# Start-up order of constant loads, constant building and engine waits in the mixer block, with placement of convolution taps and gated-norm steps

A Trainium2 kernel in raw Bass, reviewed for correctness before it was run.

## The reference

~~~python
import jax, jax.numpy as jnp
from jax import lax
import numpy as np
D_MODEL = 1024
BATCH = 1
SEQ = 2048
DEPTH = 1
D_MIX = D_MODEL
GLA_HEADS = 4
GLA_DV = 128
GLA_DK = 64
GLA_KEY = GLA_HEADS * GLA_DK
GLA_VAL = GLA_HEADS * GLA_DV
GATE_RANK = 16
GATE_TAU = 16.0
CHUNK = 64
CONV_CH = D_MIX - GLA_VAL
CONV_GROUPS = 8
CONV_W = 31
D_FF = 4 * D_MODEL
EPS = 1e-6
OFF_Q = 0
OFF_K = OFF_Q + GLA_KEY
OFF_V = OFF_K + GLA_KEY
OFF_G = OFF_V + GLA_VAL
OFF_A = OFF_G + GLA_VAL
OFF_C = OFF_A + GATE_RANK
D_IN = OFF_C + 2 * CONV_CH
kernel_name = "hybrid_gla_conformer_conv_block"
def rmsnorm(x, g):
    xf = x.astype(jnp.float32)
    y = xf * lax.rsqrt(jnp.mean(xf * xf, axis=-1, keepdims=True) + EPS)
    return (y * g.astype(jnp.float32)).astype(x.dtype)
def gla_chunked(q, k, v, log_a):
    B, S, H, DK = q.shape
    DV = v.shape[-1]
    nc = S // CHUNK
    def to_chunks(t):
        return t.astype(jnp.float32).reshape(B, nc, CHUNK, H, t.shape[-1]).transpose(1, 0, 3, 2, 4)
    qc, kc, vc, ac = map(to_chunks, (q, k, v, log_a))
    bc = jnp.cumsum(ac, axis=3)
    causal = jnp.tril(jnp.ones((CHUNK, CHUNK), dtype=bool))
    def step(state, inp):
        qi, ki, vi, bi = inp
        o_inter = jnp.einsum('bhcd,bhde->bhce', qi * jnp.exp(bi), state)
        diff = bi[:, :, :, None, :] - bi[:, :, None, :, :]
        decay = jnp.exp(jnp.where(causal[:, :, None], diff, -jnp.inf))
        scores = jnp.einsum('bhid,bhjd,bhijd->bhij', qi, ki, decay)
        o_intra = jnp.einsum('bhij,bhje->bhie', scores, vi)
        b_last = bi[:, :, -1, :]
        k_dec = ki * jnp.exp(b_last[:, :, None, :] - bi)
        new_state = jnp.exp(b_last)[..., None] * state + jnp.einsum('bhcd,bhce->bhde', k_dec, vi)
        return new_state, o_inter + o_intra
    s0 = jnp.zeros((B, H, DK, DV), jnp.float32)
    _, o = lax.scan(step, s0, (qc, kc, vc, bc))
    return o.transpose(1, 0, 3, 2, 4).reshape(B, S, H, DV).astype(v.dtype)
def causal_depthwise_conv(u, w, b):
    u_pad = jnp.pad(u, ((0, 0), (CONV_W - 1, 0), (0, 0)))
    y = lax.conv_general_dilated(
        u_pad, w[:, None, :].astype(u.dtype), window_strides=(1,), padding='VALID',
        dimension_numbers=('NWC', 'WIO', 'NWC'), feature_group_count=u.shape[-1])
    return y + b.astype(u.dtype)
def channel_group_norm(u, g, b):
    B, S, C = u.shape
    uf = u.astype(jnp.float32).reshape(B, S, CONV_GROUPS, C // CONV_GROUPS)
    mu = jnp.mean(uf, axis=-1, keepdims=True)
    var = jnp.mean(jnp.square(uf - mu), axis=-1, keepdims=True)
    y = ((uf - mu) * lax.rsqrt(var + EPS)).reshape(B, S, C)
    return (y * g.astype(jnp.float32) + b.astype(jnp.float32)).astype(u.dtype)
def setup_inputs(seed: int = 0) -> dict:
    key = jax.random.key(seed)
    ks = jax.random.split(key, 16)
    f32 = jnp.float32
    nrm = lambda k, shape, s: jax.random.normal(k, shape, f32) * s
    return {
        "x": jax.random.normal(ks[0], (BATCH, SEQ, D_MODEL), f32),
        "norm1_g": 1.0 + nrm(ks[1], (DEPTH, D_MODEL), 0.02),
        "w_in": nrm(ks[2], (DEPTH, D_MODEL, D_IN), D_MODEL ** -0.5),
        "w_gate_up": nrm(ks[3], (DEPTH, GATE_RANK, GLA_KEY), GATE_RANK ** -0.5),
        "b_gate": nrm(ks[4], (DEPTH, GLA_KEY), 0.1),
        "gla_norm_g": 1.0 + nrm(ks[5], (DEPTH, GLA_DV), 0.02),
        "conv_w": nrm(ks[6], (DEPTH, CONV_W, CONV_CH), CONV_W ** -0.5),
        "conv_b": nrm(ks[7], (DEPTH, CONV_CH), 0.02),
        "conv_norm_g": 1.0 + nrm(ks[8], (DEPTH, CONV_CH), 0.02),
        "conv_norm_b": nrm(ks[9], (DEPTH, CONV_CH), 0.02),
        "w_out": nrm(ks[10], (DEPTH, D_MIX, D_MODEL), D_MIX ** -0.5),
        "norm2_g": 1.0 + nrm(ks[11], (DEPTH, D_MODEL), 0.02),
        "w_mlp_in": nrm(ks[12], (DEPTH, D_MODEL, D_FF), D_MODEL ** -0.5),
        "w_mlp_out": nrm(ks[13], (DEPTH, D_FF, D_MODEL), D_FF ** -0.5),
        "final_norm_g": 1.0 + nrm(ks[14], (D_MODEL,), 0.02),
    }
def reference(x, norm1_g, w_in, w_gate_up, b_gate, gla_norm_g, conv_w, conv_b,
              conv_norm_g, conv_norm_b, w_out, norm2_g, w_mlp_in, w_mlp_out,
              final_norm_g):
    B, S, _ = x.shape
    h = x
    for l in range(DEPTH):
        xn = rmsnorm(h, norm1_g[l])
        proj = jnp.einsum('bsd,de->bse', xn, w_in[l])
        q = proj[..., OFF_Q:OFF_K].reshape(B, S, GLA_HEADS, GLA_DK) * (GLA_DK ** -0.5)
        k = proj[..., OFF_K:OFF_V].reshape(B, S, GLA_HEADS, GLA_DK)
        v = proj[..., OFF_V:OFF_G].reshape(B, S, GLA_HEADS, GLA_DV)
        g = proj[..., OFF_G:OFF_A]
        z = proj[..., OFF_A:OFF_C]
        a_logit = jnp.einsum('bsr,rk->bsk', z, w_gate_up[l]) + b_gate[l]
        log_a = (jax.nn.log_sigmoid(a_logit.astype(jnp.float32)) / GATE_TAU).reshape(B, S, GLA_HEADS, GLA_DK)
        o_gla = gla_chunked(q, k, v, log_a)
        o_gla = rmsnorm(o_gla, gla_norm_g[l]).reshape(B, S, GLA_VAL) * jax.nn.silu(g)
        c_in = proj[..., OFF_C:OFF_C + CONV_CH]
        c_gate = proj[..., OFF_C + CONV_CH:D_IN]
        u = c_in * jax.nn.sigmoid(c_gate)
        u = causal_depthwise_conv(u, conv_w[l], conv_b[l])
        o_conv = jax.nn.silu(channel_group_norm(u, conv_norm_g[l], conv_norm_b[l]))
        mixed = jnp.concatenate([o_gla, o_conv], axis=-1)
        h = h + jnp.einsum('bse,ed->bsd', mixed, w_out[l])
        hn = rmsnorm(h, norm2_g[l])
        ff = jnp.square(jax.nn.relu(jnp.einsum('bsd,df->bsf', hn, w_mlp_in[l])))
        h = h + jnp.einsum('bsf,fd->bsd', ff, w_mlp_out[l])
    return rmsnorm(h, final_norm_g)
_drawn_inputs = setup_inputs
def setup_inputs(seed=0):
    import zlib
    import numpy as np
    out = dict(_drawn_inputs(seed))
    spreads = {}
    factors = {'norm1_g': 2.837,
     'b_gate': 3.227,
     'gla_norm_g': 6.154,
     'conv_b': 12.181,
     'conv_norm_g': 46.253,
     'conv_norm_b': 46.171,
     'norm2_g': 9.822,
     'final_norm_g': 8.237}
    for name, (base, spread) in spreads.items():
        noise = np.random.default_rng([zlib.crc32(name.encode()), seed]).standard_normal(out[name].shape)
        drawn = base * np.exp(spread * noise) if base else spread * noise
        out[name] = __import__('jax').numpy.asarray(drawn.astype(out[name].dtype))
    for name, factor in factors.items():
        out[name] = (out[name] * factor).astype(out[name].dtype)
    return out
~~~

## The kernel before

This version passed the check below.

Parts that the change does not touch are left out, as marked.

~~~python
from contextlib import ExitStack
import concourse.bass as bass
from concourse import mybir
F32 = mybir.dt.float32
F32R = mybir.dt.float32r
BF16 = mybir.dt.bfloat16
I32 = mybir.dt.int32
ALU = mybir.AluOpType
ACT = mybir.ActivationFunctionType
P = 128
D_MODEL = 1024
SEQ = 2048
HEADS = 4
DV = 128
DK = 64
KEY = HEADS * DK
VAL = HEADS * DV
RANK = 16
TAU = 16.0
CONV_CH = D_MODEL - VAL
CONV_GROUP = CONV_CH // 8
TAPS = 31
HALO = TAPS - 1
D_FF = 4 * D_MODEL
EPS = 1e-6
OFF_Q = 0
OFF_K = OFF_Q + KEY
OFF_V = OFF_K + KEY
OFF_G = OFF_V + VAL
OFF_A = OFF_G + VAL
OFF_C = OFF_A + RANK
KT = D_MODEL // P
BLK = 512
NB = SEQ // BLK
TT = BLK // P
CT = CONV_CH // P
PAIRS = HEADS // 2
LEVELS = [64, 32, 16, 8, 4, 2, 1]
NL = len(LEVELS)
NE = NL + 2
UNIT = 512
STAGES = 4
SLOTS = 4
CONV_UNITS = 2 * 2 * CT
FRONT_UNITS = CONV_UNITS + 2 * (KEY // P) * 2 + KT + 2 * HEADS
OUT_UNITS = 2 * KT
BLOCK_UNITS = FRONT_UNITS + OUT_UNITS
OUT_END = BLOCK_UNITS - CONV_UNITS
HALF = 1024
NH = SEQ // HALF
HT = HALF // P
FC = 256
FT = FC // P
HN = 2 * FT
NF = D_FF // FC
def three_products(nc, out, w_hi, w_lo, x_hi, x_lo, first, last):
    nc.tensor.matmul(out, w_hi, x_hi, start=first, stop=False)
    nc.tensor.matmul(out, w_hi, x_lo, start=False, stop=False)
    return nc.tensor.matmul(out, w_lo, x_hi, start=False, stop=last)
def block_steps(mix, nxt):
# ... lines 61 to 122 left out
    cn += [("cn_rstd",)] + [("cn_mixed", j) for j in range(CT)]
    cn_units = CN_UNITS if nxt else [0.2] * len(cn)
    events += [(taps_end + u, e) for u, e in zip(cn_units, cn)]
    events.sort(key=lambda e: e[0])
    at = fill[0][2]
    filled = []
    for f in fill:
        while events and len(f) == 4 and events[0][0] <= at:
            filled.append(events.pop(0)[1])
        filled.append(f)
        if len(f) == 4:
            at += f[3]
    s += filled + [e for _, e in events]
    todo, steps, left = EARLY_TAPS, [], taps_end
    early_from = end - 2 * EARLY_STEPS
    for f in s:
        steps.append(f)
        if len(f) == 4:
            last = f[2] + f[3]
            if last <= taps_end:
                n = EARLY_TAPS + (ALL_TAPS - EARLY_TAPS) * last // left - todo
                if n > 0:
                    steps.append(("taps", todo, n))
                    todo += n
            elif last > early_from:
                n = EARLY_TAPS // EARLY_STEPS
                steps.append(("early_taps", (last - early_from) // 2 * n - n, n))
    assert todo == ALL_TAPS
    return steps
def first_steps():
    s = []
# ... lines 154 to 159 left out
def last_steps(end):
# ... lines 161 to 169 left out
    s = [(("gn_mixed", h), NB) for h in range(HEADS)] + [(("res_load", 0), NB)]
    for k in range(HEADS):
        s += [cn[k], out[0, k]]
    s += cn[HEADS:] + [(("res_load", 1), NB)] + [out[1, k] for k in range(HEADS)]
    for half in range(2):
        s += [out[half, k] for k in range(HEADS, KT)]
        s += [(("out_done", half, out[half, KT - 1][0][2]), NB), (("store", half), NB)]
    return end[:i], s
EARLY_STEPS = 2
EARLY_TAPS = 16
ALL_TAPS = TAPS * CT
DECAY0_AT = [0, 1, 2]
GN_AT = [4, 6]
DECAYED_AT = 3
V_GLA = 16
GLA_SPAN = 8
GLA_SPAN_SHORT = 5.5
GN_UNITS = [0.5, 2, 3.6]
CN_UNITS = [2, 4, 5, 6, 7, 8, 9, 11, 13]
def mixer_block(nc, x, norm1_g, w_in, w_gate_up, b_gate, gla_norm_g, conv_w, conv_b,
                conv_norm_g, conv_norm_b, w_out, h_dram):
    with ExitStack() as ctx:
        def sb(name, shape, dt=F32):
            return ctx.enter_context(nc.sbuf_tensor(name, shape, dt))
        def sem(name):
            return ctx.enter_context(nc.semaphore(name))
        x_nat = sb("x_nat", [P, 2, D_MODEL])
        g1_row = sb("g1_row", [P, D_MODEL])
        ssq = sb("ssq", [P, TT])
        rstd = sb("rstd", [P, TT])
# ... lines 200 to 239 left out
        k_endT = sb("k_endT", [P, PAIRS, P])
        probs = sb("probs", [P, HEADS, P])
        state = sb("state", [P, HEADS, DV])
        lvl_mask = sb("lvl_mask", [P, NL, P // 2])
        ident = sb("ident", [P, P])
        mean_dv = sb("mean_dv", [P, P])
        mean_grp = sb("mean_grp", [P, P])
        cw_col = sb("cw_col", [P, CT, TAPS])
        cb_col = sb("cb_col", [P, CT])
        cg_col = sb("cg_col", [P, CT])
        cnb_col = sb("cnb_col", [P, CT])
        gn_col = sb("gn_col", [P, 1])
        acc = ctx.enter_context(nc.psum_tensor("acc", [P, 8, 512], F32))
        consts_ld = sem("consts_ld")
        made = sem("made")
        w_ld = [sem(f"w_ld{i}") for i in range(STAGES)]
        w_hi_ok = sem("w_hi_ok")
        w_lo_ok = sem("w_lo_ok")
        w_used = sem("w_used")
        wz_ok = sem("wz_ok")
        x_ld = [sem(f"x_ld{i}") for i in range(2)]
        x_ssq = sem("x_ssq")
        x_rstd = sem("x_rstd")
        x_norm = sem("x_norm")
        xt_pe = sem("xt_pe")
        xt_hi_ok = sem("xt_hi_ok")
# ... lines 266 to 302 left out
        FIRST = first_steps()
        START = block_steps(False, True)
        BODY = block_steps(True, True)
        END, LAST = last_steps(block_steps(True, False))
        def base(b):
            if isinstance(b, int) and b <= 0:
                return 0 if b < 0 else CONV_UNITS
# ... lines 310 to 322 left out
        LAST_UNIT = NB * BLOCK_UNITS
        assert all(n % STAGES == 0 for n in (CONV_UNITS, FRONT_UNITS, OUT_UNITS))
        LOWS = 2 * TT
        def first(b):
            return isinstance(b, int) and b <= 0
        def out_bank(b, half, t):
            return (LAST_OUT_BANK if last(b) else OUT_BANK)[half][t]
        def last(b):
            return isinstance(b, int) and b == NB
        def res(m, half):
# ... lines 333 to 352 left out
        STREAMS = [sources(steps) for steps in (FIRST, START, BODY, END, [s for s, _ in LAST])]
        assert [len(u) for u in STREAMS] == [CONV_UNITS, FRONT_UNITS, BLOCK_UNITS, OUT_END, OUT_UNITS]
        @block.sync
        def _(sp):
            def load(n, src, before):
                if before is not None:
                    sp.wait_ge(w_lo_ok, before)
                dst = w_raw[:, n % STAGES, :]
                if len(src.shape) == 3:
                    dst = dst.rearrange("p (k e) -> p k e", e=P)
                sp.dma_start(dst, src).then_inc(w_ld[n % STAGES], 16)
            def load_ahead(b, i):
                n = i + SLOTS + STAGES
# ... lines 366 to 372 left out
                load(n, src, base(b) + n - STAGES + 1)
            def x_load(b, t):
                if not (isinstance(b, int) and b == 0 and t < 2):
                    sp.wait_ge(xt_pe, b * 2 * TT + 2 * (t - 1))
                if isinstance(b, int):
                    src = x_t[:, b * TT + t, :]
                else:
                    src = x_t[:, bass.ds(b * TT + t, 1), :].rearrange("p a d -> p (a d)")
                sp.dma_start(x_nat[:, t % 2, :], src).then_inc(x_ld[t % 2], 16)
            def tok(ap, b, half):
                if isinstance(b, int):
                    return ap[:, b * TT:b * TT + TT, half * 512:half * 512 + 512]
                return ap[:, bass.ds(b * TT, TT), half * 512:half * 512 + 512]
            def res_load(m, half):
                if last(m + 1):
                    sp.wait_ge(*((gn_lo, NB * HEADS) if half == 0 else (cn_f, NB * CT)))
                elif half == 0:
                    sp.wait_ge(cn_f, (m + 1) * CT)
                    sp.wait_ge(x_ssq, NB * TT if isinstance(m, int) else (m + 3) * TT)
                else:
                    sp.wait_ge(h_st, (m * 2 + half + 1) * 16)
                sp.dma_start(res(m, half)[:, :, :], tok(x_t, m, half)).then_inc(res_ld[half], 16)
            def h_store(m, half):
                sp.wait_ge(sum_ok, m * LOWS + (half + 1) * TT)
                sp.dma_start(tok(h_t, m, half), res(m, half)[:, :, :]).then_inc(h_st, 16)
            for t in range(2):
                x_load(0, t)
            sp.dma_start(g1_row[:, :], norm1_g.partition_broadcast(P)).then_inc(consts_ld, 16)
            sp.dma_start(wz_raw[:, :, :], w_in_t[:, :, OFF_A:OFF_A + RANK]).then_inc(consts_ld, 16)
            for r in range(2):
                sp.dma_start(w_up[r * RANK:(r + 1) * RANK, :], w_gate_up).then_inc(consts_ld, 16)
            for dst, src in ((bg_col, b_gate), (cb_col, conv_b), (cg_col, conv_norm_g), (cnb_col, conv_norm_b)):
                sp.dma_start(dst[:, :], src).then_inc(consts_ld, 16)
            sp.dma_start(gn_col[:, :], gla_norm_g).then_inc(h_st, 16)
            sp.dma_start(cw_col[:, :, :], conv_w).then_inc(consts_ld, 16)
            def do(step, b):
                name = step[0]
                if name in ("conv_gate", "conv_in", "qk", "g", "v", "out"):
                    for i in range(step[3]):
                        load_ahead(b, step[2] + i)
                elif name == "x_load":
                    x_load(b + 1, step[1])
                elif name == "res_load":
                    res_load(b - 1, step[1])
                elif name == "store":
                    h_store(b - 1, step[1])
            for n in range(STAGES):
                load(n, STREAMS[0][n], None)
            for t in range(2, TT):
                x_load(0, t)
            for n in range(STAGES, STAGES + SLOTS):
                load(n, STREAMS[0][n], n - STAGES + 1)
            run(sp, do)
            sp.wait_ge(h_st, (NB * 2 + 1) * 16)
        @block.gpsimd
        def _(pool):
            n_made = [0]
            def mk(ins):
                n_made[0] += 1
                ins.then_inc(made, 1)
            mk(nc.gpsimd.memset(neg_half[:, :], -0.5))
            mk(nc.gpsimd.memset(eps_col[:, :], EPS))
            mk(nc.gpsimd.memset(inv_d[:, :], 1.0 / D_MODEL))
            mk(nc.gpsimd.memset(one_col[:, :], 1.0))
            mk(nc.gpsimd.memset(ident[:, :], 0.0))
            mk(nc.gpsimd.memset(mean_dv[:, :], 1.0 / DV))
            mk(nc.gpsimd.memset(mean_grp[:, :], 0.0))
            mk(nc.gpsimd.memset(lvl_mask[:, :, :], 1.0))
            mk(nc.gpsimd.memset(ke[:, :, :, :], 0.0))
            mk(nc.gpsimd.memset(qe_head[:, :, :, :, :], 0.0))
            mk(nc.gpsimd.memset(head_cols[:, :], 0.0))
            mk(nc.gpsimd.memset(probs[:, :, :], 0.0))
            mk(nc.gpsimd.memset(state[:, :, :], 0.0))
            mk(nc.gpsimd.memset(u_sb[:, :, BLK:BLK + HALO], 0.0))
            pool.wait_ge(made, n_made[0])
            for i in range(2):
                mk(nc.gpsimd.memset(head_cols[i * DK:(i + 1) * DK, i:i + 1], 1.0))
            for g in range(P // CONV_GROUP):
                r = slice(g * CONV_GROUP, (g + 1) * CONV_GROUP)
                mk(nc.gpsimd.memset(mean_grp[r, r], 1.0 / CONV_GROUP))
                pool.wait_ge(made, n_made[0])
            mk(nc.gpsimd.affine_select(out=ident[:, :], in_=ident[:, :], compare_op=ALU.not_equal, fill=1.0,
                                       base=0, pattern=[[-1, P]], channel_multiplier=1))
            for lv, s in enumerate(LEVELS):
                m = lvl_mask[:, lv, :].rearrange("p (n s) -> p n s", s=s)
                n = P // (2 * s)
                mk(nc.gpsimd.affine_select(out=m, in_=m, compare_op=ALU.is_ge, fill=0.0, base=0,
                                           pattern=[[-2 * s, n], [0, s]], channel_multiplier=1))
            pool.wait_ge(made, n_made[0])
            for lv, s in enumerate(LEVELS):
                m = lvl_mask[:, lv, :].rearrange("p (n s) -> p n s", s=s)
                n = P // (2 * s)
                mk(nc.gpsimd.affine_select(out=m, in_=m, compare_op=ALU.is_ge, fill=0.0, base=s - 1,
                                           pattern=[[2 * s, n], [0, s]], channel_multiplier=-1))
            assert n_made[0] == MADE
            def split_lo(g, slot, stage):
                pool.wait_ge(w_hi_ok, g + 1)
                nc.gpsimd.tensor_tensor(w_lo[:, slot, :], w_raw[:, stage, :], w_hi[:, slot, :].bitcast(F32),
                                        ALU.subtract).then_inc(w_lo_ok, 1)
            def split_next(b, i):
                n = i + SLOTS
                if isinstance(b, int) and base(b) + n >= LAST_UNIT:
                    return
                split_lo(base(b) + n, n % SLOTS, n % STAGES)
            def x_rs(b, t):
                pool.wait_ge(x_ssq, b * TT + t + 1)
                for i, (a, const, op) in enumerate(((ssq, inv_d, ALU.mult), (rstd, eps_col, ALU.add),
                                                    (rstd, neg_half, ALU.pow))):
                    if i > 0:
                        pool.wait_ge(x_rstd, (b * TT + t) * 3 + i)
                    nc.gpsimd.tensor_tensor(rstd[:, t:t + 1], a[:, t:t + 1], const[:, :], op).then_inc(x_rstd, 1)
            def decayed_begin(b, c, t):
                pool.wait_ge(fac_ok, b * TT + c + 1)
                if c == 0:
                    pool.wait_ge(qk_ok, b * 4 + 4)
                if c > 0 or not first(b):
                    pool.wait_ge(score_pe, (b * TT + c) * PAIRS)
                    pool.wait_ge(kT_pe, b * TT + c)
                    pool.wait_ge(qe_ok, (b * TT + c) * 2)
                if c > 1:
                    pool.wait_ge(o_pe, b * TT + c - 1)
                elif not first(b):
                    pool.wait_ge(o_pe, b * TT + c - 1)
                nc.gpsimd.tensor_tensor(k_end[:, :, :], k_sb[:, :, t], fac[:, NL, :, :], ALU.mult)
                nc.gpsimd.tensor_tensor(q_in[:, c % 2, :, :], q_sb[:, :, t], fac[:, NL + 1, :, :], ALU.mult)
                nc.gpsimd.tensor_tensor(qk[:, :, :], q_sb[:, :, t], k_sb[:, :, t], ALU.mult)
            def do(step, b):
# ... lines 500 to 523 left out
                elif name == "cn_rstd":
                    for j in range(CT):
                        pool.wait_ge(cn_rs, b * CT * 2 + CT + j + 1)
                        nc.gpsimd.tensor_tensor(y_sb[:, j, :], y_sb[:, j, :], nr[:, j, :], ALU.mult).then_inc(cn_n, 1)
                elif name == "cn_mixed":
                    j = step[1]
                    pool.wait_ge(cn_sig, b * CT + j + 1)
                    pool.wait_ge(cn_aff, b * CT + j + 1)
                    nc.gpsimd.tensor_tensor(y_sb[:, j, :], y_sb[:, j, :], nr[:, j, :], ALU.mult).then_inc(cn_f, 1)
                    pool.wait_ge(cn_hi, b * CT + j + 1)
                    nc.gpsimd.tensor_tensor(mix_lo[:, HEADS + j, :], y_sb[:, j, :],
                                            mix_hi[:, HEADS + j, :].bitcast(F32), ALU.subtract).then_inc(cn_lo, 1)
                elif name == "gn_mixed":
                    m, h = b - 1, step[1]
                    pool.wait_ge(gn_n, m * HEADS + h + 1)
                    nc.gpsimd.tensor_tensor(o_sb[:, h, :], o_sb[:, h, :], silu_g[:, h, :], ALU.mult).then_inc(gn_f, 1)
                    pool.wait_ge(gn_hi, m * HEADS + h + 1)
                    nc.gpsimd.tensor_tensor(mix_lo[:, h, :], o_sb[:, h, :],
                                            mix_hi[:, h, :].bitcast(F32), ALU.subtract).then_inc(gn_lo, 1)
            for t in range(TT):
                x_rs(0, t)
            for g in range(SLOTS):
                split_lo(g, g, g)
            run(pool, do)
        @block.scalar
        def _(act):
            def split_hi(g, slot, stage, b, n):
                act.wait_ge(w_ld[stage], (stage_round(b, n) + 1) * 16)
                if not (isinstance(g, int) and g < SLOTS):
                    act.wait_ge(w_used, g - SLOTS + 1)
                nc.scalar.activation(w_hi[:, slot, :], w_raw[:, stage, :], ACT.Copy).then_inc(w_hi_ok, 1)
            def stage_round(b, n):
                if isinstance(b, int):
                    return (base(b) + n) // STAGES
                return b * (BLOCK_UNITS // STAGES) + n // STAGES
            def split_next(b, i):
                n = i + SLOTS
                if isinstance(b, int) and base(b) + n >= LAST_UNIT:
                    return
# ... lines 563 to 579 left out
            def do(step, b):
# ... lines 581 to 584 left out
                if name == "conv_gate":
                    m, j = b + 1, step[1]
                    act.wait_ge(w_used, base(b) + step[2] + 2)
                    if j >= 2:
                        act.wait_ge(u_ok, m * 2 * CT + 2 * (j - 1))
# ... lines 590 to 592 left out
                elif name == "z":
                    act.wait_ge(z_pe, b + 1)
                    act.wait_ge(u_ok, (b + 1) * 2 * CT)
                    if not first(b):
                        act.wait_ge(gate_pe, b * PAIRS)
                    nc.scalar.activation(z_sb, acc[0:2 * RANK, 0, :], ACT.Copy).then_inc(z_ok, 1)
                elif name == "gate":
                    j = step[1]
                    act.wait_ge(gate_pe, b * PAIRS + j + 1)
                    nc.scalar.activation(log1p_t[:, j, :], acc[:, 0, :], ACT.Abs,
                                         bias=bg_col[:, j:j + 1]).then_inc(gate_act, 1)
                elif name == "decay":
                    act.wait_ge(gate_act, b * 4 + 2)
                    nc.scalar.activation(log1p_t[:, :, :], log1p_t[:, :, :], ACT.Exp, scale=-1.0).then_inc(gate_act, 1)
                    act.wait_ge(gate_act, b * 4 + 3)
                    nc.scalar.activation(log1p_t[:, :, :], log1p_t[:, :, :], ACT.Ln,
                                         bias=one_col[:, :]).then_inc(gate_act, 1)
                elif name == "qk":
                    j = step[1]
                    act.wait_ge(w_used, base(b) + step[2] + 2)
                    if j == 0 and not first(b):
                        act.wait_ge(ke_ok, b * TT)
                    dst = (q_sb if j < PAIRS else k_sb)[:, j % PAIRS, :]
                    nc.scalar.activation(dst, acc[:, QK_BANK[j], :], ACT.Copy,
                                         scale=DK ** -0.5 if j < PAIRS else 1.0).then_inc(qk_ok, 1)
                elif name == "v_done":
                    if not first(b):
                        act.wait_ge(upd_pe, b * TT)
                    for t in range(TT):
                        if t < TT - 1:
                            act.wait_ge(v_pe, b * (TT - 1) + t + 1)
                        else:
                            act.wait_ge(w_used, base(b) + step[1] + 1)
                        nc.scalar.activation(v_sb[:, t, :], acc[:, V_BANK[t], :], ACT.Copy).then_inc(v_ok, 1)
                elif name == "g":
                    j = step[1]
                    act.wait_ge(w_used, base(b) + step[2] + 2)
                    if j >= 2:
                        act.wait_ge(silu_ok, b * HEADS + j - 1)
# ... lines 632 to 647 left out
                elif name == "gla_decayed" and step[2] == 2:
# ... lines 649 to 651 left out
                    for i in range(2):
                        r = slice(i * DK, (i + 1) * DK)
                        nc.scalar.activation(qe_head[r, :, :, i, :], qe[r, :, :, :], ACT.Copy).then_inc(qe_ok, 1)
                elif name == "gla_scores" and step[2] == 0:
                    c = step[1]
# ... lines 657 to 668 left out
                elif name == "cn_mean":
                    if step[1] == 0 and not first(b):
                        act.wait_ge(h_st, (b * 2 + 1) * 16)
                    for j in pair(step):
                        act.wait_ge(cn_dev, b * CT + j + 1)
# ... lines 674 to 683 left out
                elif name == "cn_mixed":
                    j = step[1]
                    act.wait_ge(cn_n, b * CT + j + 1)
                    nc.scalar.activation(nr[:, j, :], y_sb[:, j, :], ACT.Sigmoid, bias=cnb_col[:, j:j + 1],
                                         scale=cg_col[:, j:j + 1]).then_inc(cn_sig, 1)
                    act.wait_ge(cn_f, b * CT + j + 1)
                    if not first(b):
                        act.wait_ge(w_used, base(b) + OUT_END)
                    nc.scalar.activation(mix_hi[:, HEADS + j, :], y_sb[:, j, :], ACT.Copy).then_inc(cn_hi, 1)
                elif name == "gn_square":
# ... lines 694 to 703 left out
                    for h in range(HEADS):
                        act.wait_ge(gn_rs, b * HEADS * 2 + h + 1)
                        nc.scalar.activation(gn_r[:, h, :], gn_r[:, h, :], ACT.Exp, scale=-0.5).then_inc(gn_rs, 1)
                elif name == "gn_mixed":
                    m, h = b - 1, step[1]
                    act.wait_ge(gn_f, m * HEADS + h + 1)
                    nc.scalar.activation(mix_hi[:, h, :], o_sb[:, h, :], ACT.Copy).then_inc(gn_hi, 1)
            for t in range(TT + 1):
                if t < TT:
                    x_sq(0, t)
                if t > 0:
                    xt_hi(0, t - 1)
            act.wait_ge(made, MADE)
            act.wait_ge(consts_ld, CONSTS)
            nc.scalar.activation(wz[:, :, 0, :], wz_raw[:, :, :], ACT.Copy).then_inc(wz_ok, 1)
            for g in range(SLOTS):
                split_hi(g, g, g, -1, g)
            run(act, do)
        @block.vector
        def _(dve):
            dve.wait_ge(made, MADE)
            dve.wait_ge(consts_ld, CONSTS)
            dve.wait_ge(h_st, 16)
            def carry_wait():
                nc.vector.tensor_copy(pace[:, :], one_col[:, :])
            def tap(m, i):
                a, k = divmod(i, 2 * TAPS)
                k, j = k // 2, 2 * a + k % 2
                if k == 0:
                    dve.wait_ge(u_ok, m * 2 * CT + 2 * j + 2)
                    if not first(m):
                        dve.wait_ge(cn_lo, m * CT - CT + j + 1)
                    nc.vector.tensor_scalar(y_sb[:, j, :], u_sb[:, j, 0:BLK], cw_col[:, j, 0:1],
                                            cb_col[:, j:j + 1], ALU.mult, ALU.add).then_inc(tap_ok, 1)
                else:
                    dve.wait_ge(tap_ok, m * ALL_TAPS + i - 1)
                    nc.vector.scalar_tensor_tensor(out=y_sb[:, j, :], in0=u_sb[:, j, k:k + BLK],
                                                   scalar=cw_col[:, j, k:k + 1], in1=y_sb[:, j, :],
                                                   op0=ALU.mult, op1=ALU.add).then_inc(tap_ok, 1)
            def x_nrm(b, t):
# ... lines 744 to 747 left out
            def xt_low(b, t):
                for g in range(2):
                    dve.wait_ge(xt_hi_ok, b * 2 * TT + 2 * t + g + 1)
                    src = acc[:, X_BANKS[t][g], :].rearrange("p (k c) -> p k c", c=P)
                    at = (slice(None), slice(g * 4, g * 4 + 4), slice(t * P, (t + 1) * P))
                    nc.vector.tensor_tensor(xT_lo[at], src, xT_hi[at].bitcast(F32), ALU.subtract).then_inc(low_ok, 1)
            def do(step, b):
                name = step[0]
                if name == "conv_in":
                    m, j = b + 1, step[1]
                    if not first(m):
                        dve.wait_ge(tap_ok, m * ALL_TAPS - (0 if j >= 2 else 2 * TAPS))
                    nc.vector.tensor_copy(u_sb[:, j, 0:HALO], u_sb[:, j, BLK:BLK + HALO]).then_inc(u_ok, 1)
                    dve.wait_ge(w_used, base(b) + step[2] + 2)
                    dve.wait_ge(csig_ok, m * CT + j + 1)
                    dve.wait_ge(u_ok, m * 2 * CT + 2 * j + 1)
# ... lines 764 to 794 left out
                elif name == "out_done":
# ... lines 796 to 798 left out
                    for t in range(TT):
                        if t < TT - 1:
                            dve.wait_ge(out_pe, (m * 2 + half) * (TT - 1) + t + 1)
                        else:
                            dve.wait_ge(w_used, base(b) + step[2] + 1)
                        nc.vector.tensor_tensor(rows[:, t, :], acc[:, out_bank(b, half, t), :], rows[:, t, :],
                                                ALU.add).then_inc(sum_ok, 1)
# ... lines 806 to 823 left out
                elif name == "gla_select":
# ... lines 825 to 834 left out
                    for lv, s in enumerate(LEVELS):
                        n = P // (2 * s)
                        dve.wait_ge(probs_ok, n0 + lv + 1)
                        carry_wait()
                        dst = probs[:, hh, :].rearrange("p a (n h s) -> p a n h s", h=2, s=s)[:, :, :, 1, :]
                        src = acc[:, 2 + lv // 4, lv % 4 * P:lv % 4 * P + P].rearrange("p (a n s) -> p a n s", a=2, s=s)
                        msk = lvl_mask[:, lv, :].bitcast(I32).rearrange("p (n s) -> p n s", s=s)
                        nc.vector.copy_predicated(dst, msk.unsqueeze(1).broadcast_to([P, 2, n, s]),
                                                  src).then_inc(probs_ok, 1)
                elif name == "gla_out":
                    c = step[1]
# ... lines 846 to 873 left out
                            nc.vector.tensor_tensor(mix_lo[:, HEADS + i, :], y_sb[:, i, :],
                                                    mix_hi[:, HEADS + i, :].bitcast(F32), ALU.subtract).then_inc(cn_lo, 1)
                elif name == "gn_rstd":
                    for h in range(HEADS):
                        dve.wait_ge(gn_rs, b * HEADS * 2 + HEADS + h + 1)
                        nc.vector.scalar_tensor_tensor(out=o_sb[:, h, :], in0=o_sb[:, h, :], scalar=gn_col[:, 0:1],
                                                       in1=gn_r[:, h, :], op0=ALU.mult, op1=ALU.mult).then_inc(gn_n, 1)
            for t in range(TT + 1):
                if t < TT:
                    x_nrm(0, t)
                if t > 0:
                    xt_low(0, t - 1)
            dve.wait_ge(wz_ok, 1)
            nc.vector.tensor_tensor(wz[:, :, 1, :], wz_raw[:, :, :], wz[:, :, 0, :].bitcast(F32),
                                    ALU.subtract).then_inc(wz_ok, 1)
            run(dve, do)
        @block.tensor
        def _(pe):
            pe.wait_ge(made, MADE)
            pe.wait_ge(consts_ld, CONSTS)
            def x_tr(b, t):
                pe.wait_ge(x_norm, b * TT + t + 1)
                free_banks_x(b, t)
                for g in range(2):
                    bank = X_BANKS[t][g]
                    for k in range(4):
                        kk = g * 4 + k
                        ins = nc.tensor.transpose(acc[:, bank, k * P:(k + 1) * P],
                                                  x_nat[:, t % 2, kk * P:(kk + 1) * P], ident[:, :])
                    ins.then_inc(xt_pe, 1)
            def free_banks_x(m, t):
                if t < 2:
# ... lines 906 to 911 left out
            def weights(b, i):
                pe.wait_ge(w_lo_ok, base(b) + i + 1)
            def column_tile(step, b, bank):
                for i in range(2):
# ... lines 916 to 923 left out
            def do(step, b):
# ... lines 925 to 933 left out
                    column_tile(step, b, 0)
                elif name == "conv_in":
                    m, j = b + 1, step[1]
                    if j > 0:
                        pe.wait_ge(u_ok, m * 2 * CT + 2 * j)
                    elif not first(b):
                        pe.wait_ge(sum_ok, b * LOWS - TT + 2)
                    column_tile(step, b, 1)
                elif name == "z":
                    pe.wait_ge(csig_ok, (b + 1) * CT)
                    if first(b):
                        pe.wait_ge(wz_ok, 2)
                    for k in range(KT):
                        w = wz[:, k, :, :].rearrange("p a r -> p (a r)")
                        nc.tensor.matmul(acc[0:2 * RANK, 0, :], w, xT_hi[:, k, :], start=(k == 0), stop=False)
                        ins = nc.tensor.matmul(acc[0:2 * RANK, 0, :], w, xT_lo[:, k, :], start=False, stop=(k == KT - 1))
                    ins.then_inc(z_pe, 1)
                elif name == "gate":
                    j = step[1]
                    if j == 0:
                        pe.wait_ge(z_ok, b + 1)
                    else:
                        pe.wait_ge(gate_min, b * PAIRS + j)
                    nc.tensor.matmul(acc[:, 0, :], w_up[:, j * P:(j + 1) * P], z_sb, start=True,
                                     stop=True).then_inc(gate_pe, 1)
                elif name == "qk":
# ... lines 960 to 1068 left out
                elif name == "gla_out":
# ... lines 1070 to 1083 left out
                    for h in range(HEADS):
                        a, r = h // 2, slice(h % 2 * DK, h % 2 * DK + DK)
                        ins = nc.tensor.matmul(acc[r, 7, KEY + a * DV:KEY + (a + 1) * DV], k_endT[:, a, r],
                                               v_sb[:, c, h * DV:(h + 1) * DV], start=True, stop=True)
                    ins.then_inc(upd_pe, 1)
                elif name == "gn_sum":
                    pe.wait_ge(o_ok, (b + 1) * TT)
                    pe.wait_ge(state_ok, (b + 1) * TT * HEADS)
                    for h in range(HEADS):
                        pe.wait_ge(gn_sq, b * HEADS + h + 1)
                        nc.tensor.matmul(acc[:, GN_BANK[h], :], mean_dv[:, :], gn_r[:, h, :], start=True,
                                         stop=True).then_inc(gn_sum_pe, 1)
            for t in range(TT):
                x_tr(0, t)
            run(pe, do)
CONSTS = 16 * (1 + 1 + 2 + 4 + 1)
MADE = 16 + P // CONV_GROUP + 1 + 2 * NL
QK_BANK = [1, 1, 1, 0]
G_BANK = [1, 0, 1, 0]
X_BANKS = [(4, 5), (0, 1), (0, 1), (4, 5)]
OUT_BANK = [(4, 5, 0, 1), (0, 1, 4, 5)]
LAST_OUT_BANK = [(0, 1, 2, 3), (6, 7, 4, 5)]
V_BANK = [1, 0, 4, 5]
GN_BANK = [2, 3, 6, 7]
DIAG = (NL - 4) * P
CN_BANK = [4, 5, 4, 5]
def mlp_block(nc, h_dram, norm2_g, w_mlp_in, w_mlp_out, final_norm_g, out):
    with ExitStack() as ctx:
        def sb(name, shape, dt=F32):
            return ctx.enter_context(nc.sbuf_tensor(name, shape, dt))
        def sem(name):
            return ctx.enter_context(nc.semaphore(name))
# ... lines 1116 to 1134 left out
        ps = ctx.enter_context(nc.psum_tensor("ps", [P, 8, 512], F32))
# ... lines 1136 to 1159 left out
        NG = HT * 2
        UP = 2 * FT
# ... lines 1162 to 1178 left out
        def _(sp):
# ... lines 1180 to 1190 left out
            def weights(f, g):
                for i in range(2 * FT):
# ... lines 1193 to 1196 left out
                    else:
                        src = w2_t[:, bass.ds(g * FT + i - FT, 1), :].rearrange("p a d -> p (a d)")
                        dst = raw[:, i, :]
                    sp.dma_start(dst, src).then_inc(m_ld[i], 16)
            sp.dma_start(hn[:, 0, :], h_t[:, 0, :]).then_inc(hn_ld[0], 16)
            sp.dma_start(g2_row[:, :], norm2_g.partition_broadcast(P)).then_inc(g2_ld, 16)
            for n in range(1, HN):
                hn_load(n)
# ... lines 1205 to 1207 left out
            for t in range(HT):
                h_load(0, t)
            sp.dma_start(gf_row[:, :], final_norm_g.partition_broadcast(P)).then_inc(gf_ld, 16)
            for half in range(NH):
                if half > 0:
# ... lines 1213 to 1228 left out
        @block.gpsimd
        def _(pool):
            nc.gpsimd.memset(m_neg_half[:, :], -0.5)
            nc.gpsimd.memset(m_eps[:, :], EPS)
            nc.gpsimd.memset(m_inv_d[:, :], 1.0 / D_MODEL)
            nc.gpsimd.memset(m_ident[:, :], 0.0).then_inc(m_made, 1)
            pool.wait_ge(m_made, 1)
            nc.gpsimd.affine_select(out=m_ident[:, :], in_=m_ident[:, :], compare_op=ALU.not_equal, fill=1.0,
                                    base=0, pattern=[[-1, P]], channel_multiplier=1).then_inc(m_made, 1)
            def row_rstd(n):
                pool.wait_ge(sq_ok, n + 1)
                for i, (a, const, op) in enumerate(((m_ssq, m_inv_d, ALU.mult), (m_rstd, m_eps, ALU.add),
                                                    (m_rstd, m_neg_half, ALU.pow))):
                    if i > 0:
                        pool.wait_ge(rs_ok, 3 * n + i)
                    nc.gpsimd.tensor_tensor(m_rstd[:, n:n + 1], a[:, n:n + 1], const[:, :], op).then_inc(rs_ok, 1)
            def low(f, i):
                pool.wait_ge(m_hi_ok, f * 2 * FT + i + 1)
                nc.gpsimd.tensor_tensor(m_lo[:, i, :], raw[:, i, :], m_hi[:, i, :].bitcast(F32),
                                        ALU.subtract).then_inc(m_lo_ok, 1)
# ... lines 1249 to 1267 left out
        def _(act):
# ... lines 1269 to 1281 left out
            def last_square(half, t):
# ... lines 1283 to 1285 left out
                nc.scalar.activation(m_junk[:, :], h_sb[:, t, :], ACT.Square,
                                     accum_out=m_ssq[:, n:n + 1]).then_inc(sq_ok, 1)
            def split_hi(f, i):
                act.wait_ge(m_ld[i], (f + 1) * 16)
                if i < FT:
# ... lines 1291 to 1444 left out
def hybrid_block(nc, x, norm1_g, w_in, w_gate_up, b_gate, gla_norm_g, conv_w, conv_b, conv_norm_g,
                 conv_norm_b, w_out, norm2_g, w_mlp_in, w_mlp_out, final_norm_g, out):
    h_dram = nc.dram_tensor("h_dram", [SEQ, D_MODEL], F32).ap()
# ... lines 1448 to 1450 left out
_INS = ["x", "norm1_g", "w_in", "w_gate_up", "b_gate", "gla_norm_g", "conv_w", "conv_b", "conv_norm_g",
        "conv_norm_b", "w_out", "norm2_g", "w_mlp_in", "w_mlp_out", "final_norm_g"]
_PER_CHANNEL = ["b_gate", "gla_norm_g", "conv_w", "conv_b", "conv_norm_g", "conv_norm_b"]
def kernel(**inputs):
# ... lines 1455 to 1459 left out
    for name in _INS:
# ... lines 1461 to 1467 left out
        args.append(nc.dram_tensor(f"in_{name}", a.shape, mybir.dt.from_np(a.dtype), kind="ExternalInput").ap())
    out = nc.dram_tensor("out_h", [SEQ, D_MODEL], F32, kind="ExternalOutput").ap()
# ... lines 1470 to 1473 left out
~~~

## The change

The change aims to let the first normalisation and transposes begin sooner. It gives the norm gain its own semaphore, loads only x and that gain first, builds only the identity and the three rstd constants up front, and spreads the remaining constant building between the four row-rstd computations. The other constant loads follow the x tiles, and each engine waits for them just before it needs them. In the steady schedule, convolution taps that fell between the last output matmul of a half and its residual add now follow that add, and `GN_AT`, which places gated-norm products, goes from two positions to one earlier position.

~~~diff
--- before.py
+++ after.py
@@ -136,10 +136,12 @@
     todo, steps, left = EARLY_TAPS, [], taps_end
     early_from = end - 2 * EARLY_STEPS
     for f in s:
         steps.append(f)
-        if len(f) == 4:
-            last = f[2] + f[3]
+        if len(f) == 4 or f[0] == "out_done":
+            last = f[2] + (f[3] if len(f) == 4 else 1)
+            if f[0] == "out" and f[1][1] == KT - 1:
+                continue
             if last <= taps_end:
                 n = EARLY_TAPS + (ALL_TAPS - EARLY_TAPS) * last // left - todo
                 if n > 0:
                     steps.append(("taps", todo, n))
@@ -178,9 +180,9 @@
 EARLY_STEPS = 2
 EARLY_TAPS = 16
 ALL_TAPS = TAPS * CT
 DECAY0_AT = [0, 1, 2]
-GN_AT = [4, 6]
+GN_AT = [3]
 DECAYED_AT = 3
 V_GLA = 16
 GLA_SPAN = 8
 GLA_SPAN_SHORT = 5.5
@@ -249,8 +251,9 @@
         cg_col = sb("cg_col", [P, CT])
         cnb_col = sb("cnb_col", [P, CT])
         gn_col = sb("gn_col", [P, 1])
         acc = ctx.enter_context(nc.psum_tensor("acc", [P, 8, 512], F32))
+        g1_ld = sem("g1_ld")
         consts_ld = sem("consts_ld")
         made = sem("made")
         w_ld = [sem(f"w_ld{i}") for i in range(STAGES)]
         w_hi_ok = sem("w_hi_ok")
@@ -394,18 +397,8 @@
                 sp.dma_start(res(m, half)[:, :, :], tok(x_t, m, half)).then_inc(res_ld[half], 16)
             def h_store(m, half):
                 sp.wait_ge(sum_ok, m * LOWS + (half + 1) * TT)
                 sp.dma_start(tok(h_t, m, half), res(m, half)[:, :, :]).then_inc(h_st, 16)
-            for t in range(2):
-                x_load(0, t)
-            sp.dma_start(g1_row[:, :], norm1_g.partition_broadcast(P)).then_inc(consts_ld, 16)
-            sp.dma_start(wz_raw[:, :, :], w_in_t[:, :, OFF_A:OFF_A + RANK]).then_inc(consts_ld, 16)
-            for r in range(2):
-                sp.dma_start(w_up[r * RANK:(r + 1) * RANK, :], w_gate_up).then_inc(consts_ld, 16)
-            for dst, src in ((bg_col, b_gate), (cb_col, conv_b), (cg_col, conv_norm_g), (cnb_col, conv_norm_b)):
-                sp.dma_start(dst[:, :], src).then_inc(consts_ld, 16)
-            sp.dma_start(gn_col[:, :], gla_norm_g).then_inc(h_st, 16)
-            sp.dma_start(cw_col[:, :, :], conv_w).then_inc(consts_ld, 16)
             def do(step, b):
                 name = step[0]
                 if name in ("conv_gate", "conv_in", "qk", "g", "v", "out"):
                     for i in range(step[3]):
@@ -415,12 +408,22 @@
                 elif name == "res_load":
                     res_load(b - 1, step[1])
                 elif name == "store":
                     h_store(b - 1, step[1])
+            x_load(0, 0)
+            sp.dma_start(g1_row[:, :], norm1_g.partition_broadcast(P)).then_inc(g1_ld, 16)
+            x_load(0, 1)
             for n in range(STAGES):
                 load(n, STREAMS[0][n], None)
             for t in range(2, TT):
                 x_load(0, t)
+            sp.dma_start(wz_raw[:, :, :], w_in_t[:, :, OFF_A:OFF_A + RANK]).then_inc(consts_ld, 16)
+            for r in range(2):
+                sp.dma_start(w_up[r * RANK:(r + 1) * RANK, :], w_gate_up).then_inc(consts_ld, 16)
+            for dst, src in ((bg_col, b_gate), (cb_col, conv_b), (cg_col, conv_norm_g), (cnb_col, conv_norm_b)):
+                sp.dma_start(dst[:, :], src).then_inc(consts_ld, 16)
+            sp.dma_start(gn_col[:, :], gla_norm_g).then_inc(h_st, 16)
+            sp.dma_start(cw_col[:, :, :], conv_w).then_inc(consts_ld, 16)
             for n in range(STAGES, STAGES + SLOTS):
                 load(n, STREAMS[0][n], n - STAGES + 1)
             run(sp, do)
             sp.wait_ge(h_st, (NB * 2 + 1) * 16)
@@ -429,43 +432,47 @@
             n_made = [0]
             def mk(ins):
                 n_made[0] += 1
                 ins.then_inc(made, 1)
+            mk(nc.gpsimd.memset(ident[:, :], 0.0))
             mk(nc.gpsimd.memset(neg_half[:, :], -0.5))
             mk(nc.gpsimd.memset(eps_col[:, :], EPS))
             mk(nc.gpsimd.memset(inv_d[:, :], 1.0 / D_MODEL))
-            mk(nc.gpsimd.memset(one_col[:, :], 1.0))
-            mk(nc.gpsimd.memset(ident[:, :], 0.0))
-            mk(nc.gpsimd.memset(mean_dv[:, :], 1.0 / DV))
-            mk(nc.gpsimd.memset(mean_grp[:, :], 0.0))
-            mk(nc.gpsimd.memset(lvl_mask[:, :, :], 1.0))
-            mk(nc.gpsimd.memset(ke[:, :, :, :], 0.0))
-            mk(nc.gpsimd.memset(qe_head[:, :, :, :, :], 0.0))
-            mk(nc.gpsimd.memset(head_cols[:, :], 0.0))
-            mk(nc.gpsimd.memset(probs[:, :, :], 0.0))
-            mk(nc.gpsimd.memset(state[:, :, :], 0.0))
-            mk(nc.gpsimd.memset(u_sb[:, :, BLK:BLK + HALO], 0.0))
             pool.wait_ge(made, n_made[0])
-            for i in range(2):
-                mk(nc.gpsimd.memset(head_cols[i * DK:(i + 1) * DK, i:i + 1], 1.0))
-            for g in range(P // CONV_GROUP):
-                r = slice(g * CONV_GROUP, (g + 1) * CONV_GROUP)
-                mk(nc.gpsimd.memset(mean_grp[r, r], 1.0 / CONV_GROUP))
-                pool.wait_ge(made, n_made[0])
             mk(nc.gpsimd.affine_select(out=ident[:, :], in_=ident[:, :], compare_op=ALU.not_equal, fill=1.0,
                                        base=0, pattern=[[-1, P]], channel_multiplier=1))
-            for lv, s in enumerate(LEVELS):
-                m = lvl_mask[:, lv, :].rearrange("p (n s) -> p n s", s=s)
-                n = P // (2 * s)
-                mk(nc.gpsimd.affine_select(out=m, in_=m, compare_op=ALU.is_ge, fill=0.0, base=0,
-                                           pattern=[[-2 * s, n], [0, s]], channel_multiplier=1))
-            pool.wait_ge(made, n_made[0])
-            for lv, s in enumerate(LEVELS):
-                m = lvl_mask[:, lv, :].rearrange("p (n s) -> p n s", s=s)
-                n = P // (2 * s)
-                mk(nc.gpsimd.affine_select(out=m, in_=m, compare_op=ALU.is_ge, fill=0.0, base=s - 1,
-                                           pattern=[[2 * s, n], [0, s]], channel_multiplier=-1))
-            assert n_made[0] == MADE
+            assert n_made[0] == MADE_IDENT
+            def make_plain():
+                mk(nc.gpsimd.memset(one_col[:, :], 1.0))
+                mk(nc.gpsimd.memset(mean_dv[:, :], 1.0 / DV))
+                mk(nc.gpsimd.memset(mean_grp[:, :], 0.0))
+                mk(nc.gpsimd.memset(lvl_mask[:, :, :], 1.0))
+                mk(nc.gpsimd.memset(head_cols[:, :], 0.0))
+                mk(nc.gpsimd.memset(u_sb[:, :, BLK:BLK + HALO], 0.0))
+                mk(nc.gpsimd.memset(state[:, :, :], 0.0))
+                mk(nc.gpsimd.memset(probs[:, :, :], 0.0))
+            def make_zero_parts():
+                mk(nc.gpsimd.memset(ke[:, :, :, :], 0.0))
+                mk(nc.gpsimd.memset(qe_head[:, :, :, :, :], 0.0))
+            def make_patterns():
+                pool.wait_ge(made, n_made[0])
+                for i in range(2):
+                    mk(nc.gpsimd.memset(head_cols[i * DK:(i + 1) * DK, i:i + 1], 1.0))
+                for g in range(P // CONV_GROUP):
+                    r = slice(g * CONV_GROUP, (g + 1) * CONV_GROUP)
+                    mk(nc.gpsimd.memset(mean_grp[r, r], 1.0 / CONV_GROUP))
+                    pool.wait_ge(made, n_made[0])
+                for lv, s in enumerate(LEVELS):
+                    m = lvl_mask[:, lv, :].rearrange("p (n s) -> p n s", s=s)
+                    n = P // (2 * s)
+                    mk(nc.gpsimd.affine_select(out=m, in_=m, compare_op=ALU.is_ge, fill=0.0, base=0,
+                                               pattern=[[-2 * s, n], [0, s]], channel_multiplier=1))
+                pool.wait_ge(made, n_made[0])
+                for lv, s in enumerate(LEVELS):
+                    m = lvl_mask[:, lv, :].rearrange("p (n s) -> p n s", s=s)
+                    n = P // (2 * s)
+                    mk(nc.gpsimd.affine_select(out=m, in_=m, compare_op=ALU.is_ge, fill=0.0, base=s - 1,
+                                               pattern=[[2 * s, n], [0, s]], channel_multiplier=-1))
             def split_lo(g, slot, stage):
                 pool.wait_ge(w_hi_ok, g + 1)
                 nc.gpsimd.tensor_tensor(w_lo[:, slot, :], w_raw[:, stage, :], w_hi[:, slot, :].bitcast(F32),
                                         ALU.subtract).then_inc(w_lo_ok, 1)
@@ -539,10 +546,13 @@
                     nc.gpsimd.tensor_tensor(o_sb[:, h, :], o_sb[:, h, :], silu_g[:, h, :], ALU.mult).then_inc(gn_f, 1)
                     pool.wait_ge(gn_hi, m * HEADS + h + 1)
                     nc.gpsimd.tensor_tensor(mix_lo[:, h, :], o_sb[:, h, :],
                                             mix_hi[:, h, :].bitcast(F32), ALU.subtract).then_inc(gn_lo, 1)
-            for t in range(TT):
+            for t, make in enumerate((make_plain, make_zero_parts, make_patterns, None)):
                 x_rs(0, t)
+                if make:
+                    make()
+            assert n_made[0] == MADE
             for g in range(SLOTS):
                 split_lo(g, g, g)
             run(pool, do)
         @block.scalar
@@ -712,19 +722,17 @@
                 if t < TT:
                     x_sq(0, t)
                 if t > 0:
                     xt_hi(0, t - 1)
+            for g in range(SLOTS):
+                split_hi(g, g, g, -1, g)
             act.wait_ge(made, MADE)
             act.wait_ge(consts_ld, CONSTS)
             nc.scalar.activation(wz[:, :, 0, :], wz_raw[:, :, :], ACT.Copy).then_inc(wz_ok, 1)
-            for g in range(SLOTS):
-                split_hi(g, g, g, -1, g)
             run(act, do)
         @block.vector
         def _(dve):
-            dve.wait_ge(made, MADE)
-            dve.wait_ge(consts_ld, CONSTS)
-            dve.wait_ge(h_st, 16)
+            dve.wait_ge(g1_ld, 16)
             def carry_wait():
                 nc.vector.tensor_copy(pace[:, :], one_col[:, :])
             def tap(m, i):
                 a, k = divmod(i, 2 * TAPS)
@@ -882,16 +890,18 @@
                 if t < TT:
                     x_nrm(0, t)
                 if t > 0:
                     xt_low(0, t - 1)
+            dve.wait_ge(made, MADE)
+            dve.wait_ge(consts_ld, CONSTS)
+            dve.wait_ge(h_st, 16)
             dve.wait_ge(wz_ok, 1)
             nc.vector.tensor_tensor(wz[:, :, 1, :], wz_raw[:, :, :], wz[:, :, 0, :].bitcast(F32),
                                     ALU.subtract).then_inc(wz_ok, 1)
             run(dve, do)
         @block.tensor
         def _(pe):
-            pe.wait_ge(made, MADE)
-            pe.wait_ge(consts_ld, CONSTS)
+            pe.wait_ge(made, MADE_IDENT)
             def x_tr(b, t):
                 pe.wait_ge(x_norm, b * TT + t + 1)
                 free_banks_x(b, t)
                 for g in range(2):
@@ -942,8 +952,9 @@
                 elif name == "z":
                     pe.wait_ge(csig_ok, (b + 1) * CT)
                     if first(b):
                         pe.wait_ge(wz_ok, 2)
+                        pe.wait_ge(consts_ld, CONSTS)
                     for k in range(KT):
                         w = wz[:, k, :, :].rearrange("p a r -> p (a r)")
                         nc.tensor.matmul(acc[0:2 * RANK, 0, :], w, xT_hi[:, k, :], start=(k == 0), stop=False)
                         ins = nc.tensor.matmul(acc[0:2 * RANK, 0, :], w, xT_lo[:, k, :], start=False, stop=(k == KT - 1))
@@ -1094,10 +1105,12 @@
                         nc.tensor.matmul(acc[:, GN_BANK[h], :], mean_dv[:, :], gn_r[:, h, :], start=True,
                                          stop=True).then_inc(gn_sum_pe, 1)
             for t in range(TT):
                 x_tr(0, t)
+            pe.wait_ge(made, MADE)
             run(pe, do)
-CONSTS = 16 * (1 + 1 + 2 + 4 + 1)
+CONSTS = 16 * (1 + 2 + 4 + 1)
+MADE_IDENT = 5
 MADE = 16 + P // CONV_GROUP + 1 + 2 * NL
 QK_BANK = [1, 1, 1, 0]
 G_BANK = [1, 0, 1, 0]
 X_BANKS = [(4, 5), (0, 1), (0, 1), (4, 5)]
~~~

## The check

The check is the build for the chip, then a run in the instruction-level simulator with its race detector on. The run must end, and the outputs must be finite and agree with the reference within bounds. The ways it can end:

A. it passes
B. a data race: two accesses to the same memory (SBUF, PSUM or DRAM) that nothing orders, a PSUM bank conflict among them
C. a semaphore race: a wait that different increments can meet, or an increment or clear that is not ordered with a wait and can change what the wait sees
D. deadlock or hang: instructions wait on each other for ever, whether the build finds the cycle, the simulator stops, or the run times out
E. NaN or inf turns up in an output or on the way
F. wrong values: finite, but they differ from the reference by more than the check allows
G. a read of memory that was never written or still holds another tile's data, or an access out of bounds
H. the build refuses the kernel: no space, an operand or instruction that the hardware rules do not allow, or a check of the builder such as low-precision accumulation
I. the chip stops the program with an error

## The review, before the run

**Counts on `made`.** The up-front part is four memsets plus the `ident` affine_select, so 5, which matches `MADE_IDENT = 5`. `make_plain` adds 8 (13) and `make_zero_parts` adds 2 (15). `make_patterns` adds 2 for `head_cols`, 2 for `mean_grp` and 14 selects, reaching 33. `MADE` is 16 + 2 + 1 + 14 = 33. All increments come from Pool in program order, so PE's wait for 5 covers the `ident` select.

**Pool's own dependencies.** `pool.wait_ge(made, n_made[0])` at 4 precedes the `ident` select and also covers `inv_d`, `eps_col` and `neg_half`, which `x_rs` reads. `make_patterns` opens with a wait for 15, so every memset it overwrites has finished. A further wait separates the two waves on `lvl_mask`.

**Counts on `consts_ld`.** There are now `wz_raw`, two `w_up`, four columns and `cw_col`: 8 DMAs, 128, equal to `CONSTS`. Every wait is for the full total. `g1_row` is alone on `g1_ld`, and DVE waits 16 before `x_nrm`.

**Readers of the late constants.**
- ACT and DVE wait for `MADE` and `CONSTS` before `run`.
- DVE also waits `h_st` for `gn_col`. Every store follows `sum_ok`, which DVE raises only later, so the value 16 is unambiguous.
- PE reads `w_up` only in `gate`, after `z`, which waits `CONSTS` when `first(b)`. The FIRST steps on PE use only split weights and xT. PE waits `MADE` before `run`, so the mean matrices are covered.
- The `u_sb` halo is read first in `conv_in`, after DVE's `MADE` wait.
- `one_col` is read by `carry_wait` and by the Ln bias, both inside `run`. `x_nrm` is not shown; a `carry_wait` inside it would read `one_col` too early. Its four hidden lines fit one wait and one multiply.

**Start-up cycle check.**
- SP holds `x_load(0, 2)` until `xt_pe >= 2`.
- That needs PE `x_tr(0,0)`, then DVE `x_nrm(0,0)`, then Pool `x_rs(0,0)`, then ACT `x_sq(0,0)`; none needs the late constants.
- `x_load(0, 3)` needs `xt_pe >= 4`, hence `x_rs(0,1)`, which sits after `make_plain` only.
- The late loads then go out without waits.
- `make_patterns` follows `x_rs(0,2)`, while PE waits `MADE` only after all four `x_tr`.
- ACT `split_hi` needs the first four weight loads, which SP issues before its first blocking wait. Loads 4 to 7 need Pool `split_lo`, after the constants. No cycle.

**Later memsets against earlier work.** Before `MADE`, ACT, DVE and PE touch, among others, `x_nat`, `ssq`, `rstd`, xT, `w_hi` and `acc`. ACT's `x_sq` already overlapped the memsets before the change. The memset tensors hold persistent data, so an alias with xT is unlikely.

**Taps.** `out_done` carries its last unit in `f[2]`, so `last` equals that of the skipped `out` step. The same taps are emitted one step later, `n > 0` guards repeats, and `todo == ALL_TAPS` still holds if `taps_end` falls on that output. Taps keep their `tap_ok` waits, and `conv_in` waits `tap_ok` before moving the halo. `last_steps` slices its list with a hidden index; a slice at the first `cn_` step remains right.

**Least trusted place: `GN_AT = [3]`.** Its consumer is not shown, and the list shrinks from two entries to one. If the consumer pairs entries with fixed heads, two `gn_mixed` steps vanish and the output matmuls wait on `gn_lo` for ever, or indexing raises at build. A membership test with heads shared over the list works. The earlier position is safe: `gn_mixed` waits `gn_n` from the previous block. PE finishes the old outputs before this block's qk units, which ACT has already waited for.

**Numerics.** No arithmetic changes; each channel keeps its tap order.

A 0.77, B 0.06, C 0.03, D 0.06, E 0.01, F 0.02, G 0.02, H 0.02, I 0.01

Forecast: A

## The result

The version failed with a data race.

~~~text
RaceCondition: Serialization hazard (Pool instruction with Q7 core 4 writing SBUF partitions 64-79 then Pool instruction with Q7 core 0 writing SBUF partitions 64-79): the earlier instruction is Pool instruction #29 and engine Pool is only synchronized with Pool instructions through #28 when the current instruction issues; two Q7 cores both reading, or both writing, the same 16 SBUF partitions at the same time can corrupt data and hang the Pool engine (seen on trn2 hardware). Make the Pool engine wait for the earlier instruction's completion before it issues the current one.
Earlier instruction:
I-667 :  PL TensorTensor wait:S[x_rstd]>=8 out=[dt.float32@rstd_set+2:[[4, 128], [1, 1]]] in=[dt.float32@rstd_set+2:[[4, 128], [1, 1]], dt.float32@neg_half_set:[[1, 128], [1, 1]]] op=AluOpType.pow  update:S[x_rstd]++1
Current instruction:
I-670 :  PL Memset out=[dt.float32@head_cols_set+129:[[2, 64], [1, 1]]] mode=Const constant=1065353216  update:S[made]++1
~~~

## The repair

A later version passed the same check. Against the failing version:

~~~diff
--- before.py
+++ after.py
@@ -449,18 +449,19 @@
                 mk(nc.gpsimd.memset(head_cols[:, :], 0.0))
                 mk(nc.gpsimd.memset(u_sb[:, :, BLK:BLK + HALO], 0.0))
                 mk(nc.gpsimd.memset(state[:, :, :], 0.0))
                 mk(nc.gpsimd.memset(probs[:, :, :], 0.0))
             def make_zero_parts():
                 mk(nc.gpsimd.memset(ke[:, :, :, :], 0.0))
                 mk(nc.gpsimd.memset(qe_head[:, :, :, :, :], 0.0))
             def make_patterns():
                 pool.wait_ge(made, n_made[0])
+                pool.wait_ge(x_rstd, 9)
                 for i in range(2):
                     mk(nc.gpsimd.memset(head_cols[i * DK:(i + 1) * DK, i:i + 1], 1.0))
                 for g in range(P // CONV_GROUP):
                     r = slice(g * CONV_GROUP, (g + 1) * CONV_GROUP)
                     mk(nc.gpsimd.memset(mean_grp[r, r], 1.0 / CONV_GROUP))
                     pool.wait_ge(made, n_made[0])
                 for lv, s in enumerate(LEVELS):
                     m = lvl_mask[:, lv, :].rearrange("p (n s) -> p n s", s=s)
                     n = P // (2 * s)
~~~

## Why

The failing pair is two adjacent pieces of Pool work at start-up. Pool now runs `for t, make in enumerate((make_plain, make_zero_parts, make_patterns, None))`, so `x_rs(0, 2)` is followed directly by `make_patterns()`.

**The earlier instruction.** I-667 is a `pow` that waits for `x_rstd` >= 8 and writes column 2 of `rstd`. In `x_rs` the wait is `(b * TT + t) * 3 + i`. With b = 0, t = 2, i = 2 it is 8, so I-667 is the last step of `x_rs(0, 2)`. It covers 128 partitions, and its completion raises `x_rstd` to 9.

**The current instruction.** I-670 writes `head_cols` at offset 129, with row step 2 and 64 rows. Since 129 = 64 * 2 + 1, it starts at partition 64 in column 1, and its constant is the bit pattern of 1.0. It is the i = 1 trip of `nc.gpsimd.memset(head_cols[i * DK:(i + 1) * DK, i:i + 1], 1.0)`.

**Why they clash.** The two share no bytes. The tool judges which Q7 core works on which 16 partitions. In the full-width `pow`, core 4 writes partitions 64-79. In the memset that starts at partition 64, core 0 writes partitions 64-79. Two different cores can therefore be writing the same 16 partitions at once. The i = 0 memset starts at partition 0, so under the same mapping its cores match the `pow`'s. It is not the one reported.

**Why nothing orders them.** The only wait at the head of `make_patterns` is `pool.wait_ge(made, n_made[0])`, which is 15 there. `made` counts constant-building instructions only. The steps of `x_rs` count on `x_rstd`. The `pow`'s own wait for 8 proves that the `add` before it finished, which fits "only synchronized with Pool instructions through #28". No wait for 9 stands before the memset.

**Why the earlier version passed.** All constants were then built before any `x_rs`. Every Pool instruction ahead of the half-width memsets was counted on `made`, so the same wait covered them all. The wait inside the `mean_grp` loop also finished the last half-width memset before the full-width selects. Moving `x_rs` in between put work outside `made` directly before a half-width write.

**The repair.** One line is added: `pool.wait_ge(x_rstd, 9)`. The `pow` makes the ninth increment of `x_rstd`, because three calls make three increments each and all come from Pool. The wait therefore holds Pool until that instruction has completed. This is the ordering the message asks for, so it removes the hazard and does not merely quiet the check. It cannot deadlock on itself, since the `pow` is already issued and needs nothing later.

`GN_AT`, the tap placement, `g1_ld`, `MADE_IDENT` and the moved loads are unchanged in the repaired version, which passed. They have no part in this failure.

How #29 is counted is not derived here.

## On a chip

The tool message says two Q7 cores writing the same 16 partitions at once can corrupt data and hang the Pool engine, seen on trn2 hardware, so harm on a chip is possible if the two writes overlap in time. The Trainium skill's "GPSIMD Engine Reference" supports the premise: consecutive Pool instructions do not order one core against another without a semaphore wait. No chip run of this kernel is shown.

## The review in hindsight

The review missed the fault and gave B 0.06. The step that fell short is under "Pool's own dependencies": "`make_patterns` opens with a wait for 15, so every memset it overwrites has finished." That sentence is true of the memsets, but the paragraph considered ordering between Pool instructions only where they share bytes. It did not ask which instruction stood directly before `make_patterns` or which semaphore that one counted on.

The paragraph "Later memsets against earlier work" lists what ACT, DVE and PE touch. It leaves out Pool's own `rstd` writes.

Two things in the code bore on it, though that core 0 takes partitions 64-79 in a Pool instruction starting at partition 64 is known here from the tool message. First, the `x_rs` formula gives 9 for the completion of `x_rs(0, 2)`, and no Pool line waits for 9 before `memset(head_cols[i * DK:(i + 1) * DK, i:i + 1], 1.0)`, which starts at partition 64 for i = 1.

Second, the old code kept `pool.wait_ge(made, n_made[0])` after each `mean_grp` memset, the last one included. The `ident` select that followed needed no data from it. A wait with no data reason, behind half-width writes, could have pointed to a rule about cores.

The counts for `made` and `consts_ld` and the absence of a start-up cycle were right.

## What to carry to other kernels

When Pool work is reordered, look at each pair of Pool instructions that start at different partitions and both read, or both write, some of the same partitions, whichever comes first, and find the wait or explicit drain that covers the earlier one's completion before the later one issues, even when they share no bytes. Check that the wait really implies that completion: a wait on one counter does not by itself show that work counted on another has finished. The Trainium skill's "GPSIMD Engine Reference" says program order on Pool does not hold the Q7 cores together. A wait that seems to have no data reason may be there for this, so see what it covered before moving code across it.
